# A change to a kernel

A Trainium2 kernel in Tile for eight cores. Each change is traced through the code before it is run; then its result is given, and at the end why.

## The inputs

From the reference program:

~~~python
D_MODEL = 1024
BATCH = 1
SEQ = 1024
DEPTH = 2
N_MIXERS = 2
N_CONV_LAYERS = (DEPTH + 1) // 2
N_ATTN_LAYERS = DEPTH // 2
WIDTH = D_MODEL
N_PROJ = 4
CONV_K = 3
N_DIFF_HEADS = 8
HEAD_DIM = 64
V_DIM = 2 * HEAD_DIM
N_MAPS = 2 * N_DIFF_HEADS
NUM_BUCKETS = 32
MAX_EXACT = NUM_BUCKETS // 2
REL_MAX_DIST = 128
Q_BLOCK = 128
RMS_EPS = 1e-6
kernel_name = "hybrid_shortconv_diffattn_trunk"
_drawn_inputs = setup_float32
def setup_float32(seed: int = 0) -> dict:
    key = jax.random.key(0)
    ks = jax.random.split(key, 13)
    f32 = jnp.float32
    x = jax.random.normal(ks[0], (BATCH, SEQ, D_MODEL), f32)
    norm_g = 1.0 + 0.02 * jax.random.normal(ks[1], (DEPTH, D_MODEL), f32)
    w_in = jax.random.normal(ks[2], (DEPTH, D_MODEL, N_PROJ * WIDTH), f32) * D_MODEL ** -0.5
    w_out = jax.random.normal(ks[3], (DEPTH, WIDTH, D_MODEL), f32) * WIDTH ** -0.5
    conv_w = jax.random.normal(ks[4], (N_CONV_LAYERS, WIDTH, CONV_K), f32) * CONV_K ** -0.5
    lambda_q1 = 0.1 * jax.random.normal(ks[5], (N_ATTN_LAYERS, HEAD_DIM), f32)
    lambda_k1 = 0.1 * jax.random.normal(ks[6], (N_ATTN_LAYERS, HEAD_DIM), f32)
    lambda_q2 = 0.1 * jax.random.normal(ks[7], (N_ATTN_LAYERS, HEAD_DIM), f32)
    lambda_k2 = 0.1 * jax.random.normal(ks[8], (N_ATTN_LAYERS, HEAD_DIM), f32)
    subln_g = 1.0 + 0.02 * jax.random.normal(ks[9], (N_ATTN_LAYERS, V_DIM), f32)
    rel_bias = 0.5 * jax.random.normal(ks[10], (NUM_BUCKETS, N_MAPS), f32)
    final_g = 1.0 + 0.02 * jax.random.normal(ks[11], (D_MODEL,), f32)
    return {"x": x, "norm_g": norm_g, "w_in": w_in, "w_out": w_out, "conv_w": conv_w,
            "lambda_q1": lambda_q1, "lambda_k1": lambda_k1, "lambda_q2": lambda_q2,
            "lambda_k2": lambda_k2, "subln_g": subln_g, "rel_bias": rel_bias,
            "final_g": final_g}
def setup_float32(seed=0):
    import zlib
    import numpy as np
    out = dict(_drawn_inputs(seed))
    spreads = {}
    factors = {'lambda_q1': 64.0,
     'lambda_q2': 3.051,
     'lambda_k2': 4.731,
     'subln_g': 21.768,
     'final_g': 8.003}
    for name, (base, spread) in spreads.items():
        noise = np.random.default_rng([zlib.crc32(name.encode()), seed]).standard_normal(out[name].shape)
        drawn = base * np.exp(spread * noise) if base else spread * noise
        out[name] = __import__('jax').numpy.asarray(drawn.astype(out[name].dtype))
    for name, factor in factors.items():
        out[name] = (out[name] * factor).astype(out[name].dtype)
    return out
def setup_inputs():
    return {k: jnp.asarray(v).astype(jnp.bfloat16) for k, v in setup_float32(0).items()}
~~~

## The kernel

This version passes the check below. Parts that the changes do not touch are left out, as marked.

~~~python
import math
import ml_dtypes
import numpy as np
import concourse.bass as bass
from concourse import mybir
A = mybir.AluOpType
AF = mybir.ActivationFunctionType
AX = mybir.AxisListType.X
BF = mybir.dt.bfloat16
F32 = mybir.dt.float32
W8 = ("core_a", "core_b", "hbm")
CHUNKS = ((0, 4), (4, 8))
NT = 8
EPS = 1e-6
LAMBDA_INIT = 0.8 - 0.6 * math.exp(-0.3)
MASK = -1e30
SYNC = mybir.DependencyInfo(mybir.DependencyClass.Sync, mybir.DependencyReason.DATA)
def input_shard_spec():
    return {
        "x": (None, None, W8),
        "conv_w": (None, W8, None),
        "rel_bias": (None, W8),
    }
def _bucket(d):
    d = np.asarray(d, np.int64)
    ds = np.maximum(d, 1).astype(np.float32)
    large = 16 + (np.log(ds / np.float32(16)) / np.float32(math.log(8)) * np.float32(16)).astype(np.int32)
    return np.where(d < 16, d, np.minimum(large, 31))
def _onehots():
    oh = np.zeros((33, 2, 384), np.float32)
    for x in range(383):
        for j, d in ((0, 255 - x), (1, x - 127)):
            if d < 0:
                oh[32, j, x] = 1.0
            else:
                oh[int(_bucket(d)), j, x] += 1.0
                oh[31, j, x] -= 1.0
    return oh.reshape(33, 768)
class Plan:
    HOP = 0.13
    def __init__(self, banks, start):
        self.tasks, self.banks, self.start, self.parts = {}, banks, start, {}
    def add(self, name, eng, dur, deps, fn, take=None, free=(), lag=0.0, at=0.0, bonus=0.0):
        assert name not in self.tasks, name
        key = name if isinstance(name, str) else " ".join(map(str, name))
        eng = MOVED.get(key, eng)
        if isinstance(dur, dict):
            dur = dur[eng]
        self.tasks[name] = dict(name=name, key=key, eng=eng, dur=dur, deps=list(deps), fn=fn, take=take, free=tuple(free),
                                lag=lag, at=at, bonus=bonus + BONUS.get(key, 0.0))
        return eng
    def split(self, name, keys):
        self.tasks[name]["take"] = (keys[0], len(keys))
        for k in keys:
            self.parts[k] = 1
    def order(self):
        T = self.tasks
        users, prio, left = {n: [] for n in T}, {}, {}
        for t in T.values():
            for d in t["deps"]:
                users[d].append(t["name"])
            for k in t["free"]:
                left[k] = left.get(k, 0) + 1
        wait = {n: len(t["deps"]) for n, t in T.items()}
        topo = [n for n in T if not wait[n]]
        for n in topo:
# ... lines 67 to 76 left out
        ready = {e: [] for e in self.start}
        wait = {n: len(t["deps"]) for n, t in T.items()}
        when = {n: t["at"] for n, t in T.items()}
        for n, t in T.items():
            if not wait[n]:
                ready[t["eng"]].append((when[n], -prio[n], t["key"], n))
        free_at, out, back = dict(self.start), [], []
# ... lines 84 to 125 left out
    def emit(self, fill):
        busy = self.start["PE"]
        for s, n in self.order():
            t = self.tasks[n]
            if t["eng"] == "PE":
                if s - busy > 0.5:
                    fill[0] += int((s - busy) * 0.7 / 0.2625)
                busy = s + t["dur"]
            t["fn"]()
        fill[0] = 0
BONUS = {
# ... lines 137 to 172 left out
MOVED = {}
def kernel(tc, ins, outs):
    nc = tc.nc
    out = outs[0]
    G = [list(range(8))]
    PE, DVE, ACT, POOL, SP = nc.tensor, nc.vector, nc.scalar, nc.gpsimd, nc.sync
    C = len(CHUNKS)
# ... lines 180 to 182 left out
    scr = nc.dram_tensor("bias_scr", [2, 768], BF)
    ET = mybir.EngineType
    with tc.sbuf_pool(name="sb", bufs=1) as sb, tc.sbuf_pool(name="wk", bufs=2) as wk, \
            tc.psum_pool(name="mm", bufs=8) as pmm:
        def mm_tile(name):
            t = pmm.tile([128, 512], F32, name=name, tag="mm")
            if fill[0]:
                n, fill[0] = fill[0], 0
                warm(t[:], n)
            return t
        def warm(dst, n):
            for _ in range(n):
                PE.matmul(dst, lhsT=ones[:, 0:128], rhs=ones[:], start=True, stop=True)
        fill = [0]
        def big_tile(name):
            return mm_tile(name)[:]
        xs = [sb.tile([128, 4, 128], BF, name=f"xs{c}") for c in range(2)]
        def load_xs(c):
            SP.dma_start(out=xs[c][:], in_=ins["x"][0, c * 512:(c + 1) * 512].rearrange("(t p) d -> p t d", p=128))
        cs = sb.tile([128, 2, 128], BF, name="cs")
        cw = sb.tile([128, 3], BF, name="cw")
        ng = sb.tile([128, 1], BF, name="ng")
# ... lines 205 to 207 left out
        ident, flip = cs[:, 0], cs[:, 1]
        pid = SP.partition_id()
        wi = [sb.tile([128, 4, 8, 128], BF, name=f"wi{l}") for l in range(2)]
        wo = [sb.tile([128, 8, 1024], BF, name=f"wo{l}") for l in range(2)]
        def load_wi(l, g):
            wv = ins["w_in"][l].rearrange("(k p) (g c) -> p g k c", p=128, g=4)
            return SP.dma_start(out=wi[l][:, g], in_=wv[:, g, :, bass.ds(pid * 128, 128)])
        def load_wo(l, j):
            wv = ins["w_out"][l].rearrange("(r p) d -> p r d", p=128)
            return SP.dma_start(out=wo[l][:, 2 * j:2 * j + 2], in_=wv[:, 2 * j:2 * j + 2])
        def after(ins_, dep):
            tc.add_manual_dep(ins_.ins, dep.ins.name, SYNC, reason="pace the load")
            return ins_
        SP.dma_start(out=ng[:], in_=ins["norm_g"][0, bass.ds(pid * 128, 128)].unsqueeze(1))
        load_xs(1)
        load_wi(0, 3)
        ones = sb.tile([128, 512], BF, name="ones")
        DVE.memset(ones[:], 1.0)
        mhalf = sb.tile([128, 8], F32, name="mhalf")
        DVE.memset(mhalf[:], -0.5)
        rb = sb.tile([33, 2], BF, name="rb")
        DVE.memset(rb[32:33, :], MASK)
        v0 = sb.tile([128, 2 + NT * 128], BF, name="v0")
        DVE.memset(v0[:, 0:2], 0.0)
        def shared(name, shape, dt=BF):
            return [sb.tile(shape, dt, name=f"{name}{c}") for c in range(2)]
        xall0 = shared("xall0_", [128, 8, 512])
        pall = shared("pall", [128, 8, 4], F32)
        yall = [shared(f"yall{l}_", [128, 8, 64]) for l in range(2)]
        xres = shared("xres", [128, 8, 64])
        xall1 = [shared(f"xall1{h}_", [128, 8, 256]) for h in range(2)]
        fall = [shared(f"fall{h}_", [128, 8, 256]) for h in range(2)]
        allbufs = [t[:] for grp in (xall0, pall, xres, *yall, *xall1, *fall) for t in grp]
        x1b = shared("x1b", [128, 512])
        qT = sb.tile([128, NT * 128], BF, name="qT")
        kT = sb.tile([128, NT * 128], BF, name="kT")
        szT = sb.tile([128, NT * 128], BF, name="szT")
        va = sb.tile([128, NT, 128], BF, name="va")
        y1 = shared("y1", [128, 512])
        hk = sb.tile([128, 2, 256], BF, name="hk")
        nlam = sb.tile([128, 1], F32, name="nlam")
        with tc.collective(replica_groups=G, shared_outs=allbufs, sems=18) as cc, \
                tc.manual_schedule(engines={ET.PE, ET.DVE, ET.Activation, ET.Pool}):
            sems = iter(cc.sems)
            def allgather(dst, src, rows=False):
                s = next(sems)
                pat = "R p f -> S (R p) f" if rows else "R p f -> S p R f"
                inc = cc.remote_dma_broadcast_einops(dst, src, remote_sem=s, repeat=pat)
                cc.wait_inc(s, inc, acquire=[dst])
            def alltoall(dst, src):
                s = next(sems)
                inc = cc.remote_dma_broadcast_einops(dst, src.rearrange("p (s f) -> p s f", s=8), remote_sem=s,
                                                     rearrange="R P S F -> S P R F")
                cc.wait_inc(s, inc, acquire=[dst])
            marks = {}
            def x_stage(c, fill):
                ps = big_tile("xt")
                warm(ps, fill)
                for t in range(4):
                    PE.matmul(ps[:, t * 128:(t + 1) * 128], lhsT=xs[c][:, t], rhs=ident, start=True, stop=True)
                if c == 0:
                    DVE.tensor_copy(ngf[:], ng[:])
                xg = wk.tile([128, 512], BF, name="xg")
                marks["xg", c] = DVE.tensor_scalar(out=xg[:], in0=ps[:], scalar1=ngf[:, 0:1], scalar2=None, op0=A.mult)
                return ps, xg
            def x_square(c):
                sq = wk.tile([128, 4, 128], BF, name="sq")
                ACT.activation(out=sq[:], in_=xs[c][:], func=AF.Square)
                return sq
            def x_sums(c, sq):
                sm = wk.tile([128, 4], F32, name="xsum")
                marks["row", c] = DVE.reduce_sum(out=sm[:], in_=sq[:], axis=AX)
                allgather(pall[c][:], sm[:])
            def x_keep(c, ps):
                xT = wk.tile([128, 512], BF, name="xT")
                ACT.activation(out=xT[:], in_=ps[:], func=AF.Copy)
                return xT
            ngf = sb.tile([128, 1], F32, name="ngf")
            sqA = x_square(0)
            psA, xgA = x_stage(0, 7)
            allgather(xall0[0][:], xgA[:])
            after(load_wi(0, 1), marks["xg", 0])
            x_sums(0, sqA)
# ... lines 291 to 293 left out
            psB, xgB = x_stage(1, 5)
            allgather(xall0[1][:], xgB[:])
            x_sums(1, sqB)
            xTA = x_keep(0, psA)
            xTB = x_keep(1, psB)
            zw = big_tile("warm")
            warm(zw, 5)
            alltoall(xres[0][:], xTA[:])
            alltoall(xres[1][:], xTB[:])
            for j in range(4):
                after(load_wo(0, j), marks["row", 1])
            oh = sb.tile([33, 768], BF, name="oh")
            lam4 = sb.tile([128, 4, 64], BF, name="lam4")
            sg = sb.tile([128, 1], BF, name="sg")
            fgp = sb.tile([128, 512], BF, name="fgp")
            g8 = sb.tile([8, 128], BF, name="g8")
            SP.dma_start(out=g8[:], in_=ins["norm_g"][1].rearrange("(k p) -> k p", k=8))
            SP.dma_start(out=oh[:], in_=ohs[:])
            SP.dma_start(out=rb[0:32, :], in_=ins["rel_bias"][:, :])
            SP.dma_start(out=sg[:], in_=ins["subln_g"].rearrange("o d -> d o"))
            for i, n in enumerate(("lambda_q1", "lambda_k1", "lambda_q2", "lambda_k2")):
                SP.dma_start(out=lam4[:, i], in_=ins[n][:, :].to_broadcast([128, 64]))
            for h in range(2):
                SP.dma_start(out=fgp[h * 64:(h + 1) * 64], in_=ins["final_g"][h * 512:(h + 1) * 512].unsqueeze(0).to_broadcast([64, 512]))
            fold = sb.tile([128, 128], F32, name="fold")
            id2 = sb.tile([128, 64], BF, name="id2")
            DVE.tensor_tensor(out=id2[:], in0=ident[:, 0:64], in1=ident[:, 64:128], op=A.add)
            for h in range(2):
                DVE.tensor_scalar(out=fold[:, h * 64:(h + 1) * 64], in0=id2[:], scalar1=1.0 / 1024.0, scalar2=None, op0=A.mult)
            cdiag = sb.tile([128, 3, 128], BF, name="cdiag")
            cwf = sb.tile([128, 3], F32, name="cwf")
            g1 = sb.tile([128, 8], F32, name="g1")
            sgf = sb.tile([128, 1], F32, name="sgf")
            P = Plan(8, {"PE": 17.0, "DVE": 17.0, "ACT": 17.0, "POOL": 17.0})
            N5 = 0.2625
            X = {}
            def sbt(key, shape, dt=BF, name=None, bufs=None):
                kw = {} if bufs is None else {"bufs": bufs}
                X[key] = wk.tile(shape, dt, name=name or key[0], **kw)
                return X[key]
            def tt(eng, out, a, b, op=A.mult):
                return eng.tensor_tensor(out=out, in0=a, in1=b, op=op)
            def act(out, in_, func=AF.Copy, **kw):
                return ACT.activation(out=out, in_=in_, func=func, **kw)
            def gate0(g, c, dst, ks):
                for k in ks:
                    m = PE.matmul(dst, lhsT=wi[0][:, g, k], rhs=xall0[c][:, k], start=(k == 0), stop=(k == 7))
                return m
            def gate1(g, c, dst, ks):
                d = dst.rearrange("p (r f) -> p r f", r=8)
                for k in ks:
                    xv = xall1[k // 4][c][:].rearrange("p r (k f) -> p r k f", k=4)
                    PE.matmul(d, lhsT=wi[1][:, g, k], rhs=xv[:, :, k % 4], start=(k == 0), stop=(k == 7))
            def gate(name, c, l, g, deps, deps2=(), at=0.0):
                def half(ks):
                    def f():
                        if 0 in ks:
                            X[name, c] = big_tile(name)
                        r = (gate0 if l == 0 else gate1)(g, c, X[name, c], ks)
                        marks[name, c] = r
                    return f
                P.add((name, c), "PE", 4 * N5, deps, half(range(0, 4)), take=((name, c), 1), at=at)
                P.add((name + "'", c), "PE", 4 * N5, [(name, c), *deps2], half(range(4, 8)))
            def move(name, eng, cols, deps, dst, src, free, scale=1.0):
                e = P.add(name, eng, {"ACT": 0.06 + cols * 0.00083, "DVE": 0.13 + cols * 0.00094}, deps, None, free=free)
                if e == "ACT":
                    f = lambda: act(dst(), src(), scale=scale)
                elif scale == 1.0:
                    f = lambda: DVE.tensor_copy(dst(), src())
                else:
                    f = lambda: DVE.tensor_scalar(out=dst(), in0=src(), scalar1=scale, scalar2=None, op0=A.mult)
                P.tasks[name]["fn"] = f
            def rsqrt_own(tag, c, ss_dep, pre):
                def pf():
                    X["pf" + tag, c] = mm_tile("pf")
                    PE.matmul(X["pf" + tag, c][:, 0:1], lhsT=fold[:], rhs=X["ss" + tag, c][:], start=True, stop=True)
                P.add(("pf" + tag, c), "PE", 0.15, [ss_dep], pf, take=(("pf" + tag, c), 1))
                def ms():
                    m = sbt(("oms", c), [128, 1], F32)
                    DVE.tensor_scalar(out=m[:], in0=X["pf" + tag, c][:, 0:1], scalar1=EPS, scalar2=None, op0=A.add)
                P.add(("ms" + tag, c), "DVE", 0.07, [("pf" + tag, c)], ms, free=[("pf" + tag, c)])
                def pw():
                    tt(POOL, sbt(("orn" + tag, c), [128, 1], F32)[:], X["oms", c][:], mhalf[:, 0:1], A.pow)
                P.add(("pw" + tag, c), "POOL", 0.51, [("ms" + tag, c)], pw, lag=0.05)
            def collective(name, c, deps, fn, lag, bonus=0.0):
                P.add((name, c), "POOL", 0.06, deps, fn, lag=lag, bonus=bonus)
            def f_cw():
                DVE.tensor_scalar(out=cwf[:], in0=cw[:], scalar1=0.5, scalar2=None, op0=A.mult)
                for j in range(3):
                    DVE.tensor_scalar(out=cdiag[:, j], in0=ident, scalar1=cwf[:, j:j + 1], scalar2=None, op0=A.mult)
            P.add("cdiag", "DVE", 0.7, [], f_cw, at=17.8)
            def f_pg():
                X["pg"] = mm_tile("pg")
                PE.matmul(X["pg"][:, 0:8], lhsT=g8[:], rhs=ident[0:8, 0:8], start=True, stop=True)
            P.add("pg", "PE", 0.1, [], f_pg, take=("pg", 1), at=34.0)
            P.add("g1", "DVE", 0.08, ["pg"], lambda: DVE.tensor_copy(g1[:], X["pg"][:, 0:8]), free=["pg"])
            def f_pb():
                X["pb"] = mm_tile("pb")
                PE.matmul(X["pb"][0:2, 0:384], lhsT=rb[:], rhs=oh[:, 0:384], start=True, stop=True)
            P.add("pb", "PE", 0.2, [], f_pb, take=("pb", 1), at=34.0)
            def f_gs():
                gs = wk.tile([2, 384], BF, name="gs")
                DVE.tensor_copy(gs[:], X["pb"][0:2, 0:384])
                SP.dma_start(out=scr[:, 0:384], in_=gs[:])
                for m in range(2):
                    SP.dma_start(out=hk[:, m], in_=bass.AP(tensor=scr, offset=m * 768, ap=[[1, 128], [1, 256]]))
            P.add("hk", "DVE", 0.47, ["pb"], f_gs, lag=6.0, free=["pb"])
            def f_lpr():
                tt(DVE, sbt("lpr", [128, 2, 64], F32, "lpr")[:], lam4[:, 0:4:2], lam4[:, 1:4:2])
# ... lines 403 to 407 left out
            P.add("sgf", "DVE", 0.07, [], lambda: DVE.tensor_scalar(
                out=sgf[:], in0=sg[:], scalar1=0.5 * (1.0 - LAMBDA_INIT), scalar2=None, op0=A.mult), at=35.0)
            def layer0(c):
                ax = (17.5, 25.0)[c]
                ar = (17.6, 25.4)[c]
                gate("z0", c, 0, 3, [], at=ax)
                gate("c0", c, 0, 1, [], at=max(ax, 19.7))
                gate("u0", c, 0, 2, [], at=max(ax, 21.2))
                gate("b0", c, 0, 0, [], at=max(ax, 22.7))
                def ms():
                    tot, m = sbt(("tot", c), [128, 4], F32), sbt(("ms", c), [128, 4], F32)
                    DVE.reduce_sum(out=tot[:], in_=pall[c][:].rearrange("p r t -> p t r"), axis=AX)
                    DVE.tensor_scalar(out=m[:], in0=tot[:], scalar1=1.0 / 1024.0, scalar2=EPS, op0=A.mult, op1=A.add)
                P.add(("ms", c), "DVE", 0.35, [], ms, at=ar)
                P.add(("rc", c), "POOL", 1.0, [("ms", c)], lambda: tt(
                    POOL, sbt(("rc", c), [128, 4], F32)[:], X["ms", c][:], mhalf[:, 0:4], A.pow))
                P.add(("dg", c), "DVE", 0.6, [("rc", c)], lambda: tt(
                    DVE, sbt(("dg", c), [128, 4, 128])[:], ident.unsqueeze(1).to_broadcast([128, 4, 128]),
                    X["rc", c][:].unsqueeze(2).to_broadcast([128, 4, 128])))
                def pr():
                    p = X["pr", c] = mm_tile("pr")
                    PE.matmul(p[:], lhsT=ones[:, 0:128], rhs=X["dg", c][:].rearrange("p t f -> p (t f)"), start=True, stop=True)
                P.add(("pr", c), "PE", N5, [("dg", c)], pr, take=(("pr", c), 1))
                P.add(("r1", c), "ACT", 0.48, [("pr", c)], lambda: act(sbt(("r1", c), [128, 512])[:], X["pr", c][:]), free=[("pr", c)])
                P.add(("r2", c), "ACT", 0.48, [("pr", c)], lambda: act(sbt(("r2", c), [128, 512])[:], X["pr", c][:], AF.Square), free=[("pr", c)])
                P.add(("z1", c), "DVE", 0.6, [("r1", c), ("z0'", c)], lambda: tt(
                    DVE, sbt(("z1", c), [128, 512])[:], X["z0", c], X["r1", c][:]), free=[("z0", c)])
                P.add(("th", c), "ACT", 0.52, [("z1", c)], lambda: act(sbt(("th", c), [128, 512])[:], X["z1", c][:], AF.Tanh, scale=0.5))
                P.add(("zr", c), "DVE", 0.34, [("z1", c)], lambda: tt(DVE, sbt(("zr", c), [128, 512])[:], X["z1", c][:], X["r1", c][:]))
                P.add(("t1", c), "DVE", 0.6, [("th", c), ("zr", c)], lambda: DVE.scalar_tensor_tensor(
                    out=sbt(("t1", c), [128, 512])[:], in0=X["th", c][:], scalar=1.0, in1=X["zr", c][:], op0=A.add, op1=A.mult))
                P.add(("c1", c), "DVE", 0.6, [("r2", c), ("c0'", c)], lambda: tt(
                    DVE, sbt(("c1", c), [128, 512])[:], X["c0", c], X["r2", c][:]), free=[("c0", c)])
                o = c * 512
                P.add(("v0", c), "DVE", 0.6, [("c1", c), ("u0'", c)], lambda: tt(
                    DVE, v0[:, o + 2:o + 514], X["u0", c], X["c1", c][:]), free=[("u0", c)])
                def cv():
                    p = X["cv", c] = mm_tile("cv")
                    for j in range(3):
                        PE.matmul(p[:], lhsT=cdiag[:, j], rhs=v0[:, o + j:o + j + 512], start=(j == 0), stop=(j == 2))
                P.add(("cv", c), "PE", 3 * N5, [("v0", c), "cdiag"] + ([("v0", 0)] if c else []), cv, take=(("cv", c), 1))
                P.add(("m0", c), "DVE", 0.6, [("cv", c), ("t1", c)], lambda: tt(
                    DVE, sbt(("m0", c), [128, 512])[:], X["cv", c][:], X["t1", c][:]), free=[("cv", c)])
                def fy():
                    y = tt(DVE, sbt(("y0", c), [128, 512])[:], X["b0", c], X["m0", c][:])
                    for g in ((0, 1, 2), (3,))[c]:
                        after(load_wi(1, g), y)
                P.add(("y0", c), "DVE", 0.6, [("m0", c), ("b0'", c)], fy, free=[("b0", c)])
                collective("a2a0", c, [("y0", c)], lambda: alltoall(yall[0][c][:], X["y0", c][:]), (3.0, 2.0)[c])
            def out_proj(l, c, deps, at=0.0):
                def mm():
                    ps = X["o", l, c] = big_tile("o")
                    if l == 0:
                        for j in range(4):
                            for h in range(2):
                                PE.matmul(ps[h * 64:(h + 1) * 64, j * 128:(j + 1) * 128], lhsT=xres[c][:, h * 4 + j], rhs=ident,
                                          start=(j == 0), stop=False)
                    else:
                        PE.matmul(ps, lhsT=ident, rhs=x1b[c][:], start=True, stop=False)
                    for k in range(8):
                        for h in range(2):
                            PE.matmul(ps[h * 64:(h + 1) * 64, :], lhsT=yall[l][c][:, k], rhs=wo[l][:, k, h * 512:(h + 1) * 512],
                                      start=False, stop=(k == 7))
                P.add(("o", l, c), "PE", 2.5, deps, mm, take=(("o", l, c), 1), at=at)
                def sq():
                    s = sbt(("ss%d" % l, c), [128, 1], F32)
                    act(sbt("osq", [128, 512], BF, "osq")[:], X["o", l, c], AF.Square, accum_out=s[:])
                P.add(("sq", l, c), "ACT", 0.6, [("o", l, c)], sq, free=[("o", l, c)])
                rsqrt_own(str(l), c, ("sq", l, c), None)
            def next_x(c):
                move(("x1", c), "DVE", 512, [("o", 0, c)], lambda: x1b[c][:], lambda: X["o", 0, c], free=[("o", 0, c)])
                P.add(("odg", c), "DVE", 0.17, [("pw0", c)], lambda: DVE.tensor_scalar(
                    out=sbt(("odg", c), [128, 128])[:], in0=ident, scalar1=X["orn0", c][:, 0:1], scalar2=None, op0=A.mult))
                def xt():
                    pt = X["xt", c] = mm_tile("x1t")
                    for j in range(4):
                        PE.matmul(pt[:, j * 128:(j + 1) * 128], lhsT=x1b[c][:, j * 128:(j + 1) * 128], rhs=X["odg", c][:], start=True, stop=True)
                P.add(("xt", c), "PE", 0.27, [("x1", c), ("odg", c)], xt, take=(("xt", c), 1))
                def xg():
                    g = sbt(("xg1", c), [128, 8, 64])
                    m = DVE.tensor_tensor(out=g[:].rearrange("p (h j) f -> p j h f", h=2),
                                          in0=X["xt", c][:].rearrange("p (j h f) -> p j h f", j=4, h=2),
                                          in1=g1[:].rearrange("p (h j) -> p j h", h=2).unsqueeze(3).to_broadcast([128, 4, 2, 64]),
                                          op=A.mult)
                    if c == 1:
                        for j in range(4):
                            after(load_wo(1, j), m)
                P.add(("xg", c), "DVE", 0.6, [("xt", c), "g1"], xg, free=[("xt", c)])
                for h in range(2):
                    P.add(("ag1", c, h), "POOL", 0.06, [("xg", c)] + [("ag1", c, 0)] * h, lambda h=h: allgather(
                        xall1[h][c][:], X["xg1", c][:, 4 * h:4 * h + 4].rearrange("p k f -> p (k f)")), lag=(2.3, 3.75)[h])
            def proj1(c):
                sl = slice(c * 512, (c + 1) * 512)
                gate("q", c, 1, 0, [("ag1", c, 0)], [("ag1", c, 1)])
                gate("k", c, 1, 1, [("ag1", c, 0)], [("ag1", c, 1)])
                gate("z", c, 1, 3, [("ag1", c, 0)], [("ag1", c, 1)])
                move(("qe", c), "ACT", 512, [("q'", c)], lambda: qT[:, sl], lambda: X["q", c], free=[("q", c)], scale=0.125)
                move(("ke", c), ("DVE", "ACT")[c], 512, [("k'", c)], lambda: kT[:, sl], lambda: X["k", c], free=[("k", c)])
                P.add(("tz", c), "ACT", 0.48, [("z'", c)], lambda: act(sbt(("tz", c), [128, 512])[:], X["z", c], AF.Tanh, scale=0.5), free=[("z", c)])
                P.add(("sz", c), "DVE", 0.6, [("tz", c)], lambda: DVE.scalar_tensor_tensor(
                    out=szT[:, sl], in0=X["tz", c][:], scalar=1.0, in1=X["z", c], op0=A.add, op1=A.mult), free=[("z", c)])
                def v(h2):
                    def f():
                        if h2 == 0:
                            X["v", c] = big_tile("v")
                        for t in range(2 * h2, 2 * h2 + 2):
                            for k in range(8):
                                for h in range(2):
                                    PE.matmul(X["v", c][h * 64:(h + 1) * 64, t * 128:(t + 1) * 128],
                                              lhsT=xall1[k // 4][c][:, 2 * t + h, (k % 4) * 64:(k % 4 + 1) * 64], rhs=wi[1][:, 2, k],
                                              start=(k == 0), stop=(k == 7))
                    return f
                P.add(("v", c), "PE", 1.1, [("ag1", c, 1)], v(0), take=(("v", c), 1))
                P.add(("v'", c), "PE", 1.1, [("v", c)], v(1))
                move(("ve", c), "ACT", 512, [("v'", c)], lambda: va[:, 4 * c:4 * c + 4],
                     lambda: X["v", c].rearrange("p (t f) -> p t f", t=4), free=[("v", c)])
            def attn(t):
                c, i = divmod(t, 4)
                kw = (t + 1) * 128
                qk = [("qe", c)] + [("ke", j) for j in range(c + 1)] + ["hk"]
                nb = (t + 4) // 4
                def scores(ms):
                    def f():
                        tiles = {(m, b): big_tile("sp") for m in ms for b in range(nb)}
                        for (m, b), x in tiles.items():
                            X["sp", t, m, b] = x
                        sbt(("nm", t), [128, 2], F32, "nm", 4)
                        sbt(("sm", t), [128, 2], F32, "sm", 4)
                        if nb == 2:
                            sbt(("nb", t), [128, 2, 2], F32, "nb", 4)
                            sbt(("sb", t), [128, 2, 2], F32, "sb", 4)
                        for b in range(nb):
                            b0, b1 = b * 512, min(b * 512 + 512, kw)
                            lo = max(b0, (t - 1) * 128)
                            for m in ms:
                                p = slice(m * 64, m * 64 + 64)
                                PE.matmul(tiles[m, b][:, 0:b1 - b0], lhsT=qT[p, t * 128:(t + 1) * 128], rhs=kT[p, b0:b1],
                                          start=True, stop=(lo >= b1))
                            if lo < b1:
                                for m in ms:
                                    PE.matmul(tiles[m, b][:, lo - b0:b1 - b0], lhsT=flip, rhs=hk[:, m, lo - (t - 1) * 128:b1 - (t - 1) * 128],
                                              start=False, stop=True)
                    return f
                def exp(m, b):
                    def f():
                        if ("p", t, m) not in X:
                            sbt(("p", t, m), [128, 1024], BF, f"p{m}", 6)
                        b0, b1 = b * 512, min(b * 512 + 512, kw)
                        s = X["sm", t][:, m:m + 1] if nb == 1 else X["sb", t][:, b, m:m + 1]
                        act(X["p", t, m][:, b0:b1], X["sp", t, m, b][:, 0:b1 - b0], AF.Exp, bias=X["nm", t][:, m:m + 1], accum_out=s)
                    return f
                def mx(m, b):
                    def f():
                        w = min(512, kw - b * 512)
                        o = X["nm", t][:, m:m + 1] if nb == 1 else X["nb", t][:, b, m:m + 1]
                        DVE.tensor_reduce(out=o, in_=X["sp", t, m, b][:, 0:w], axis=AX, op=A.max, negate=True)
                    return f
# ... lines 565 to 578 left out
                def rr():
                    DVE.reciprocal(sbt(("rr", t), [128, 2], F32, "rr", 4)[:], X["sm", t][:])
# ... lines 581 to 589 left out
                    def mix(b=b, n=n):
                        pa = X["pa", t, b] = mm_tile("pa")
                        if ("aT", t) not in X:
                            sbt(("aT", t), [128, 1024], BF, "aT", 4)
                        for j in range(n):
                            d, sl = pa[:, j * 128:(j + 1) * 128], slice((b + j) * 128, (b + j + 1) * 128)
                            PE.matmul(d, lhsT=X["p", t, 0][:, sl], rhs=ident, start=True, stop=False)
                            PE.matmul(d, lhsT=X["p", t, 1][:, sl], rhs=ident, start=False, stop=True)
# ... lines 598 to 601 left out
                def av():
                    po = X["po", t] = mm_tile("po")
                    for k in range(t + 1):
                        PE.matmul(po[:, 0:128], lhsT=X["aT", t][:, k * 128:(k + 1) * 128], rhs=va[:, k], start=(k == 0), stop=(k == t))
                P.add(("av", t), "PE", (t + 1) * N5 / 4, evs + [("ve", j) for j in range(c + 1)], av, take=(("po", t), 1))
                def sq():
                    act(sbt("jk", [128, 128], BF, "jk")[:], X["po", t][:, 0:128], AF.Square, scale=X["rr", t][:, 0:1],
                        accum_out=sbt(("as", t), [128, 1], F32, "ass", 4)[:])
                P.add(("sa", t), "ACT", 0.35, [("av", t)], sq)
                P.add(("na", t), "DVE", 0.07, [("sa", t)], lambda: DVE.tensor_scalar(
                    out=sbt(("am", t), [128, 1], F32, "ams", 4)[:], in0=X["as", t][:], scalar1=1.0 / 128.0, scalar2=EPS, op0=A.mult, op1=A.add))
                P.add(("pw", t), "POOL", 0.51, [("na", t)], lambda: tt(
                    POOL, sbt(("rn", t), [128, 1], F32, "arn", 4)[:], X["am", t][:], mhalf[:, 0:1], A.pow))
                P.add(("ob", t), "DVE", 0.32, [("pw", t)], lambda: DVE.tensor_scalar(
                    out=sbt(("ob", t), [128, 128], BF, "ob", 4)[:], in0=X["po", t][:, 0:128], scalar1=X["rr", t][:, 0:1],
                    scalar2=X["rn", t][:, 0:1], op0=A.mult, op1=A.mult), free=[("po", t)])
                def ot():
                    pt = X["ot", t] = pmm.tile([128, 1024], BF, name="ot", tag="mm")
                    PE.transpose(pt[:, 0:128], X["ob", t][:], ident)
                P.add(("ot", t), "PE", 0.1, [("ob", t)], ot, take=(("ot", t), 1))
                P.add(("yt", t), "DVE", 0.27, [("ot", t), ("sz", c), "sgf"], lambda: DVE.scalar_tensor_tensor(
                    out=y1[c][:, i * 128:(i + 1) * 128], in0=X["ot", t][:, 0:128], scalar=sgf[:, 0:1],
                    in1=szT[:, t * 128:(t + 1) * 128], op0=A.mult, op1=A.mult), free=[("ot", t)])
            def finish(c):
                P.add(("fo", c), "DVE", 0.66, [("pw1", c)], lambda: DVE.scalar_tensor_tensor(
                    out=sbt(("fo", c), [128, 512])[:], in0=X["o", 1, c], scalar=X["orn1", c][:, 0:1], in1=fgp[:],
                    op0=A.mult, op1=A.mult), free=[("o", 1, c)])
                def send():
                    for h in range(2):
                        allgather(fall[h][c][:], X["fo", c][:, h * 256:(h + 1) * 256])
                    for h in range(2):
                        for q in range(2):
                            o = q * 512 + h * 256
                            SP.dma_start(out=out[0, c * 512:(c + 1) * 512, o:o + 256].rearrange("(r p) d -> p r d", r=8),
                                         in_=fall[h][c][q * 64:(q + 1) * 64])
                collective("agf", c, [("fo", c)], send, (8.0, 3.0)[c])
            for c in range(2):
                layer0(c)
                out_proj(0, c, [("a2a0", c)], at=33.2)
                next_x(c)
                proj1(c)
            for t in range(NT):
                attn(t)
            for c in range(2):
                collective("a2a1", c, [("yt", 4 * c + i) for i in range(4)], lambda c=c: alltoall(yall[1][c][:], y1[c][:]), 2.0)
                out_proj(1, c, [("a2a1", c)], at=66.0)
                finish(c)
            P.emit(fill)
~~~

## The check

Each version is built for the chip and then run in the instruction-level simulator with its race detector on. The run must end, and the outputs must be finite and agree with the reference within bounds. A version can fail by a data race, a semaphore race, a deadlock, NaN or inf, wrong values, a read of memory that it has not written, or a refusal by the build. The simulator fills memory that was never written with NaN and refuses most reads of bytes that still belong to an earlier tile. Tile gives a tile its slot at its first write; tiles of one tag take their slots in the order in which the code first writes them, while other ready work may be reordered; a deadlock over slots is found when the kernel is built. The race detector takes semaphore waits and drains, with what follows from them, as order. Queue order serves between TensorE's matmuls and transposes, except in the row-tile case below; on another engine it does not order a compute instruction's write after an earlier compute instruction's read, whatever the distance. It also counts as data races, when nothing orders them, two engines on one PSUM bank and 32-partition quadrant, reads included; two matmuls from different row tiles of one tiling mode into one bank and quadrant; and two Pool instructions in which different Q7 cores both read or both write the same 16 partitions, the cores being counted from each operand's start partition. A wait on an engine's compute instruction covers its earlier compute instructions. Most reads of SBUF or PSUM bytes last written under another tensor's name are refused, padding included.

## Change 1, to the kernel above

~~~diff
--- before.py
+++ after.py
@@ -11,6 +11,7 @@
 W8 = ("core_a", "core_b", "hbm")
 CHUNKS = ((0, 4), (4, 8))
 NT = 8
+SUBS = ((0, 0, 1), (1, 0, 2), (1, 1, 2))
 EPS = 1e-6
 LAMBDA_INIT = 0.8 - 0.6 * math.exp(-0.3)
 MASK = -1e30
@@ -233,20 +234,21 @@
             return [sb.tile(shape, dt, name=f"{name}{c}") for c in range(2)]
         xall0 = shared("xall0_", [128, 8, 512])
         pall = shared("pall", [128, 8, 4], F32)
-        yall = [shared(f"yall{l}_", [128, 8, 64]) for l in range(2)]
+        yall0 = shared("yall0_", [128, 8, 64])
+        yall1 = [sb.tile([128, 8, 64 // n], BF, name=f"yall1_{s}") for s, (c, b, n) in enumerate(SUBS)]
         xres = shared("xres", [128, 8, 64])
         xall1 = [shared(f"xall1{h}_", [128, 8, 256]) for h in range(2)]
         fall = [shared(f"fall{h}_", [128, 8, 256]) for h in range(2)]
-        allbufs = [t[:] for grp in (xall0, pall, xres, *yall, *xall1, *fall) for t in grp]
+        allbufs = [t[:] for grp in (xall0, pall, xres, yall0, yall1, *xall1, *fall) for t in grp]
         x1b = shared("x1b", [128, 512])
         qT = sb.tile([128, NT * 128], BF, name="qT")
         kT = sb.tile([128, NT * 128], BF, name="kT")
         szT = sb.tile([128, NT * 128], BF, name="szT")
         va = sb.tile([128, NT, 128], BF, name="va")
-        y1 = shared("y1", [128, 512])
+        y1 = [sb.tile([128, 512 // n], BF, name=f"y1_{s}") for s, (c, b, n) in enumerate(SUBS)]
         hk = sb.tile([128, 2, 256], BF, name="hk")
         nlam = sb.tile([128, 1], F32, name="nlam")
-        with tc.collective(replica_groups=G, shared_outs=allbufs, sems=18) as cc, \
+        with tc.collective(replica_groups=G, shared_outs=allbufs, sems=19) as cc, \
                 tc.manual_schedule(engines={ET.PE, ET.DVE, ET.Activation, ET.Pool}):
             sems = iter(cc.sems)
             def allgather(dst, src, rows=False):
@@ -280,8 +282,12 @@
                 allgather(pall[c][:], sm[:])
             def x_keep(c, ps):
                 xT = wk.tile([128, 512], BF, name="xT")
-                ACT.activation(out=xT[:], in_=ps[:], func=AF.Copy)
+                ACT.activation(out=by_owner(xT[:], c), in_=by_token(ps[:], c), func=AF.Copy)
                 return xT
+            def by_token(ap, c):
+                return ap if c == 0 else ap.rearrange("p (b s f) -> p b s f", b=2, s=8)
+            def by_owner(ap, c):
+                return ap if c == 0 else ap.rearrange("p (s b f) -> p b s f", b=2, s=8)
             ngf = sb.tile([128, 1], F32, name="ngf")
             sqA = x_square(0)
             psA, xgA = x_stage(0, 7)
@@ -305,7 +311,7 @@
             oh = sb.tile([33, 768], BF, name="oh")
             lam4 = sb.tile([128, 4, 64], BF, name="lam4")
             sg = sb.tile([128, 1], BF, name="sg")
-            fgp = sb.tile([128, 512], BF, name="fgp")
+            fgp = {n: sb.tile([128, 512 // n], BF, name=f"fgp{n}") for n in (1, 2)}
             g8 = sb.tile([8, 128], BF, name="g8")
             SP.dma_start(out=g8[:], in_=ins["norm_g"][1].rearrange("(k p) -> k p", k=8))
             SP.dma_start(out=oh[:], in_=ohs[:])
@@ -313,18 +319,23 @@
             SP.dma_start(out=sg[:], in_=ins["subln_g"].rearrange("o d -> d o"))
             for i, n in enumerate(("lambda_q1", "lambda_k1", "lambda_q2", "lambda_k2")):
                 SP.dma_start(out=lam4[:, i], in_=ins[n][:, :].to_broadcast([128, 64]))
-            for h in range(2):
-                SP.dma_start(out=fgp[h * 64:(h + 1) * 64], in_=ins["final_g"][h * 512:(h + 1) * 512].unsqueeze(0).to_broadcast([64, 512]))
-            fold = sb.tile([128, 128], F32, name="fold")
+            for n, g in fgp.items():
+                f, w = 64 // n, 512 // n
+                for q in range(2 * n):
+                    SP.dma_start(out=g[q * f:(q + 1) * f], in_=ins["final_g"][q * w:(q + 1) * w].unsqueeze(0).to_broadcast([f, w]))
+            folds = {n: sb.tile([128, 128], F32, name=f"fold{n}") for n in (1, 2)}
             id2 = sb.tile([128, 64], BF, name="id2")
+            id4 = sb.tile([128, 32], BF, name="id4")
             DVE.tensor_tensor(out=id2[:], in0=ident[:, 0:64], in1=ident[:, 64:128], op=A.add)
-            for h in range(2):
-                DVE.tensor_scalar(out=fold[:, h * 64:(h + 1) * 64], in0=id2[:], scalar1=1.0 / 1024.0, scalar2=None, op0=A.mult)
+            DVE.tensor_tensor(out=id4[:], in0=id2[:, 0:32], in1=id2[:, 32:64], op=A.add)
+            for n, m in ((1, id2), (2, id4)):
+                DVE.tensor_scalar(out=folds[n][:].rearrange("p (q f) -> p q f", q=2 * n), in0=m[:].unsqueeze(1).to_broadcast([128, 2 * n, 64 // n]),
+                                  scalar1=1.0 / 1024.0, scalar2=None, op0=A.mult)
             cdiag = sb.tile([128, 3, 128], BF, name="cdiag")
             cwf = sb.tile([128, 3], F32, name="cwf")
             g1 = sb.tile([128, 8], F32, name="g1")
             sgf = sb.tile([128, 1], F32, name="sgf")
-            P = Plan(8, {"PE": 17.0, "DVE": 17.0, "ACT": 17.0, "POOL": 17.0})
+            P = Plan(8, {"PE": 17.0, "DVE": 17.0, "ACT": 17.0, "POOL": 17.0, "DMA": 17.0})
             N5 = 0.2625
             X = {}
             def sbt(key, shape, dt=BF, name=None, bufs=None):
@@ -340,10 +351,14 @@
                     m = PE.matmul(dst, lhsT=wi[0][:, g, k], rhs=xall0[c][:, k], start=(k == 0), stop=(k == 7))
                 return m
             def gate1(g, c, dst, ks):
-                d = dst.rearrange("p (r f) -> p r f", r=8)
                 for k in ks:
-                    xv = xall1[k // 4][c][:].rearrange("p r (k f) -> p r k f", k=4)
-                    PE.matmul(d, lhsT=wi[1][:, g, k], rhs=xv[:, :, k % 4], start=(k == 0), stop=(k == 7))
+                    if c == 0:
+                        d = dst.rearrange("p (r f) -> p r f", r=8)
+                        xv = xall1[k // 4][c][:].rearrange("p r (k f) -> p r k f", k=4)[:, :, k % 4]
+                    else:
+                        d = dst.rearrange("p (b r f) -> p b r f", b=2, r=8)
+                        xv = xall1[k // 4][c][:].rearrange("p r (k b f) -> p k b r f", k=4, b=2)[:, k % 4]
+                    PE.matmul(d, lhsT=wi[1][:, g, k], rhs=xv, start=(k == 0), stop=(k == 7))
             def gate(name, c, l, g, deps, deps2=(), at=0.0):
                 def half(ks):
                     def f():
@@ -366,7 +381,7 @@
             def rsqrt_own(tag, c, ss_dep, pre):
                 def pf():
                     X["pf" + tag, c] = mm_tile("pf")
-                    PE.matmul(X["pf" + tag, c][:, 0:1], lhsT=fold[:], rhs=X["ss" + tag, c][:], start=True, stop=True)
+                    PE.matmul(X["pf" + tag, c][:, 0:1], lhsT=pre[:], rhs=X["ss" + tag, c][:], start=True, stop=True)
                 P.add(("pf" + tag, c), "PE", 0.15, [ss_dep], pf, take=(("pf" + tag, c), 1))
                 def ms():
                     m = sbt(("oms", c), [128, 1], F32)
@@ -449,31 +464,42 @@
                 P.add(("m0", c), "DVE", 0.6, [("cv", c), ("t1", c)], lambda: tt(
                     DVE, sbt(("m0", c), [128, 512])[:], X["cv", c][:], X["t1", c][:]), free=[("cv", c)])
                 def fy():
-                    y = tt(DVE, sbt(("y0", c), [128, 512])[:], X["b0", c], X["m0", c][:])
+                    y = tt(DVE, by_owner(sbt(("y0", c), [128, 512])[:], c), by_token(X["b0", c], c), by_token(X["m0", c][:], c))
                     for g in ((0, 1, 2), (3,))[c]:
                         after(load_wi(1, g), y)
                 P.add(("y0", c), "DVE", 0.6, [("m0", c), ("b0'", c)], fy, free=[("b0", c)])
-                collective("a2a0", c, [("y0", c)], lambda: alltoall(yall[0][c][:], X["y0", c][:]), (3.0, 2.0)[c])
-            def out_proj(l, c, deps, at=0.0):
+                collective("a2a0", c, [("y0", c)], lambda: alltoall(yall0[c][:], X["y0", c][:]), (3.0, 2.0)[c])
+            def out_proj(l, c, deps, at=0.0, sub=None):
+                s = c if l == 0 else sub
+                c, b, n = (c, 0, 1) if l == 0 else SUBS[sub]
+                Q, F = 2 * n, 64 // n
+                W = 1024 // Q
                 def mm():
-                    ps = X["o", l, c] = big_tile("o")
+                    ps = X["o", l, s] = big_tile("o")[:, 0:W]
                     if l == 0:
                         for j in range(4):
                             for h in range(2):
                                 PE.matmul(ps[h * 64:(h + 1) * 64, j * 128:(j + 1) * 128], lhsT=xres[c][:, h * 4 + j], rhs=ident,
                                           start=(j == 0), stop=False)
+                    elif n == 1:
+                        PE.matmul(ps, lhsT=ident, rhs=x1b[c][:], start=True, stop=False)
                     else:
-                        PE.matmul(ps, lhsT=ident, rhs=x1b[c][:], start=True, stop=False)
+                        for q in range(4):
+                            r = (q // 2) * 64 + b * 32
+                            PE.matmul(ps[q * 32:(q + 1) * 32, :], lhsT=ident[:, r:r + 32],
+                                      rhs=x1b[c][:, (q % 2) * 256:(q % 2 + 1) * 256], start=True, stop=False,
+                                      tile_position=(0, q * 32))
+                    ya = yall0[c] if l == 0 else yall1[s]
                     for k in range(8):
-                        for h in range(2):
-                            PE.matmul(ps[h * 64:(h + 1) * 64, :], lhsT=yall[l][c][:, k], rhs=wo[l][:, k, h * 512:(h + 1) * 512],
+                        for q in range(Q):
+                            PE.matmul(ps[q * F:(q + 1) * F, :], lhsT=ya[:, k], rhs=wo[l][:, k, q * W:(q + 1) * W],
                                       start=False, stop=(k == 7))
-                P.add(("o", l, c), "PE", 2.5, deps, mm, take=(("o", l, c), 1), at=at)
+                P.add(("o", l, s), "PE", 2.5 / n, deps, mm, take=(("o", l, s), 1), at=at)
                 def sq():
-                    s = sbt(("ss%d" % l, c), [128, 1], F32)
-                    act(sbt("osq", [128, 512], BF, "osq")[:], X["o", l, c], AF.Square, accum_out=s[:])
-                P.add(("sq", l, c), "ACT", 0.6, [("o", l, c)], sq, free=[("o", l, c)])
-                rsqrt_own(str(l), c, ("sq", l, c), None)
+                    a = sbt(("ss%d" % l, s), [128, 1], F32)
+                    act(sbt("osq", [128, 512], BF, "osq")[:, 0:W], X["o", l, s], AF.Square, accum_out=a[:])
+                P.add(("sq", l, s), "ACT", 0.2 + 0.4 / n, [("o", l, s)], sq, free=[("o", l, s)])
+                rsqrt_own(str(l), s, ("sq", l, s), folds[n])
             def next_x(c):
                 move(("x1", c), "DVE", 512, [("o", 0, c)], lambda: x1b[c][:], lambda: X["o", 0, c], free=[("o", 0, c)])
                 P.add(("odg", c), "DVE", 0.17, [("pw0", c)], lambda: DVE.tensor_scalar(
@@ -495,12 +521,13 @@
                 P.add(("xg", c), "DVE", 0.6, [("xt", c), "g1"], xg, free=[("xt", c)])
                 for h in range(2):
                     P.add(("ag1", c, h), "POOL", 0.06, [("xg", c)] + [("ag1", c, 0)] * h, lambda h=h: allgather(
-                        xall1[h][c][:], X["xg1", c][:, 4 * h:4 * h + 4].rearrange("p k f -> p (k f)")), lag=(2.3, 3.75)[h])
+                        xall1[h][c][:], X["xg1", c][:, 4 * h:4 * h + 4].rearrange("p k f -> p (k f)")))
+                    P.add(("agd1", c, h), "DMA", 1.46, [("ag1", c, h)], lambda: None, lag=0.8)
             def proj1(c):
                 sl = slice(c * 512, (c + 1) * 512)
-                gate("q", c, 1, 0, [("ag1", c, 0)], [("ag1", c, 1)])
-                gate("k", c, 1, 1, [("ag1", c, 0)], [("ag1", c, 1)])
-                gate("z", c, 1, 3, [("ag1", c, 0)], [("ag1", c, 1)])
+                gate("q", c, 1, 0, [("agd1", c, 0)], [("agd1", c, 1)])
+                gate("k", c, 1, 1, [("agd1", c, 0)], [("agd1", c, 1)])
+                gate("z", c, 1, 3, [("agd1", c, 0)], [("agd1", c, 1)])
                 move(("qe", c), "ACT", 512, [("q'", c)], lambda: qT[:, sl], lambda: X["q", c], free=[("q", c)], scale=0.125)
                 move(("ke", c), ("DVE", "ACT")[c], 512, [("k'", c)], lambda: kT[:, sl], lambda: X["k", c], free=[("k", c)])
                 P.add(("tz", c), "ACT", 0.48, [("z'", c)], lambda: act(sbt(("tz", c), [128, 512])[:], X["z", c], AF.Tanh, scale=0.5), free=[("z", c)])
@@ -512,17 +539,24 @@
                             X["v", c] = big_tile("v")
                         for t in range(2 * h2, 2 * h2 + 2):
                             for k in range(8):
+                                if c == 1:
+                                    b, j = divmod(t, 2)
+                                    xv = xall1[k // 4][c][:].rearrange("p r (k b f) -> p k b r f", k=4, b=2)
+                                    PE.matmul(X["v", c][:, t * 128:(t + 1) * 128], lhsT=xv[:, k % 4, b, 4 * j:4 * j + 4],
+                                              rhs=wi[1][:, 2, k], start=(k == 0), stop=(k == 7))
+                                    continue
                                 for h in range(2):
                                     PE.matmul(X["v", c][h * 64:(h + 1) * 64, t * 128:(t + 1) * 128],
                                               lhsT=xall1[k // 4][c][:, 2 * t + h, (k % 4) * 64:(k % 4 + 1) * 64], rhs=wi[1][:, 2, k],
                                               start=(k == 0), stop=(k == 7))
                     return f
-                P.add(("v", c), "PE", 1.1, [("ag1", c, 1)], v(0), take=(("v", c), 1))
+                P.add(("v", c), "PE", 1.1, [("agd1", c, 1)], v(0), take=(("v", c), 1))
                 P.add(("v'", c), "PE", 1.1, [("v", c)], v(1))
                 move(("ve", c), "ACT", 512, [("v'", c)], lambda: va[:, 4 * c:4 * c + 4],
                      lambda: X["v", c].rearrange("p (t f) -> p t f", t=4), free=[("v", c)])
             def attn(t):
-                c, i = divmod(t, 4)
+                c = t // 4
+                s, j = next((s, t % (4 // n)) for s, (e, b, n) in enumerate(SUBS) if e == c and (t % 4) // (4 // n) == b)
                 kw = (t + 1) * 128
                 qk = [("qe", c)] + [("ke", j) for j in range(c + 1)] + ["hk"]
                 nb = (t + 4) // 4
@@ -620,21 +654,26 @@
                     PE.transpose(pt[:, 0:128], X["ob", t][:], ident)
                 P.add(("ot", t), "PE", 0.1, [("ob", t)], ot, take=(("ot", t), 1))
                 P.add(("yt", t), "DVE", 0.27, [("ot", t), ("sz", c), "sgf"], lambda: DVE.scalar_tensor_tensor(
-                    out=y1[c][:, i * 128:(i + 1) * 128], in0=X["ot", t][:, 0:128], scalar=sgf[:, 0:1],
+                    out=y1[s][:, j * 128:(j + 1) * 128], in0=X["ot", t][:, 0:128], scalar=sgf[:, 0:1],
                     in1=szT[:, t * 128:(t + 1) * 128], op0=A.mult, op1=A.mult), free=[("ot", t)])
-            def finish(c):
-                P.add(("fo", c), "DVE", 0.66, [("pw1", c)], lambda: DVE.scalar_tensor_tensor(
-                    out=sbt(("fo", c), [128, 512])[:], in0=X["o", 1, c], scalar=X["orn1", c][:, 0:1], in1=fgp[:],
-                    op0=A.mult, op1=A.mult), free=[("o", 1, c)])
-                def send():
-                    for h in range(2):
-                        allgather(fall[h][c][:], X["fo", c][:, h * 256:(h + 1) * 256])
-                    for h in range(2):
-                        for q in range(2):
-                            o = q * 512 + h * 256
-                            SP.dma_start(out=out[0, c * 512:(c + 1) * 512, o:o + 256].rearrange("(r p) d -> p r d", r=8),
-                                         in_=fall[h][c][q * 64:(q + 1) * 64])
-                collective("agf", c, [("fo", c)], send, (8.0, 3.0)[c])
+            def finish(s):
+                c, b, n = SUBS[s]
+                W = 512 // n
+                P.add(("fo", s), "DVE", 0.13 + 0.53 / n, [("pw1", s)], lambda: DVE.scalar_tensor_tensor(
+                    out=sbt(("fo", s), [128, W])[:], in0=X["o", 1, s], scalar=X["orn1", s][:, 0:1], in1=fgp[n][:],
+                    op0=A.mult, op1=A.mult), free=[("o", 1, s)])
+                bufs = (fall[0][0], fall[1][0]) if n == 1 else (fall[b][1],)
+                for h, buf in enumerate(bufs):
+                    P.add(("agf", s, h), "POOL", 0.06, [("fo", s)], lambda h=h, buf=buf: allgather(
+                        buf[:], X["fo", s][:, h * 256:(h + 1) * 256]))
+                    P.add(("agd", s, h), "DMA", 1.46, [("agf", s, h)], lambda: None, lag=1.0)
+                    def store(h=h, buf=buf):
+                        f = 64 // n
+                        tok = out[0, c * 512 + b * 256:c * 512 + b * 256 + 512 // n]
+                        for q in range(2 * n):
+                            o = q * W + h * 256
+                            SP.dma_start(out=tok[:, o:o + 256].rearrange("(r p) d -> p r d", r=8), in_=buf[q * f:(q + 1) * f])
+                    P.add(("st", s, h), "DMA", 1.6, [("agd", s, h)] + [("st", s, 0)] * h, store, lag=2.0)
             for c in range(2):
                 layer0(c)
                 out_proj(0, c, [("a2a0", c)], at=33.2)
@@ -642,8 +681,11 @@
                 proj1(c)
             for t in range(NT):
                 attn(t)
-            for c in range(2):
-                collective("a2a1", c, [("yt", 4 * c + i) for i in range(4)], lambda c=c: alltoall(yall[1][c][:], y1[c][:]), 2.0)
-                out_proj(1, c, [("a2a1", c)], at=66.0)
-                finish(c)
+            for s, (c, b, n) in enumerate(SUBS):
+                k = 4 // n
+                P.add(("a2a1", s), "POOL", 0.06, [("yt", 4 * c + b * k + i) for i in range(k)],
+                      lambda s=s: alltoall(yall1[s][:], y1[s][:]))
+                P.add(("a2d1", s), "DMA", 0.3, [("a2a1", s)], lambda: None, lag=1.6)
+                out_proj(1, c, [("a2d1", s)], at=66.0, sub=s)
+                finish(s)
             P.emit(fill)
~~~

### Trace

1. Inventory, in diff order.
   - `SUBS` names three units: chunk 0 whole, and chunk 1 in two halves.
   - `yall` becomes `yall0` (two [128,8,64]) and `yall1` ([128,8,64], [128,8,32], [128,8,32]). `y1` becomes widths 512, 256, 256. `sems` goes 18 to 19.
   - `x_keep` and `fy` write chunk 1 through `by_owner`/`by_token`.
   - `fgp` and `fold` become pairs. `id4` is new, and the Plan gets a "DMA" row.
   - `gate1` and `v` take new xall1 views for c=1.
   - `out_proj` works per unit, with four 32-partition column tiles for n=2.
   - `next_x`, `finish` and the final loop split sends, modelled delays and stores. `attn` writes `y1[s]`.

2. Are there enough semaphores? Each allgather or alltoall takes one `next(sems)`. pall 2, xall0 2, xres 2, a2a0 2, ag1 4 make 12. a2a1 gives 3, for 15. agf gives two for s=0 and one each for s=1 and s=2, for 19. The number matches, and no semaphore serves two transfers.

3. Does chunk 1's token order survive layer 0? `by_token` reads column b*256+s*32+f. `by_owner` writes column s*64+b*32+f. The alltoall cuts at 64, so owner s holds tokens s*32+f and 256+s*32+f at local positions f and 32+f. `xT` and `y0` use the same pair, so xres and yall0 agree. First trip b=0,s=0,f=0 gives 0 to 0; middle b=1,s=3,f=5 gives 357 to 229; last 511 to 511. Both helpers are defined before `x_keep` is called. The output has three free dims, as the existing `xg` tensor_tensor already has, and every SBUF operand starts at partition 0.

4. Does `gate1` undo this order? `xall1` holds [r, k, 64 local tokens]. For c=1, `"p r (k b f) -> p k b r f"` indexed at k%4 gives [128,2,8,32], and `d` is [128,2,8,32]. Column b*256+r*32+f is the actual token. Strides are 32, 256, 1 and the last element lies in row r=7. 512 fp32 columns fill one bank.

5. Does `v` pick the right 128 tokens? t=0: b=0, j=0, r 0..3, tokens 0..127. t=2: b=1, j=0, tokens 256..383. t=3: r 4..7 of b=1, tokens 384..511. The stationary operand is [128,4,32], 128 columns, and the SBUF page of the Trainium skill describes an operand as step and count pairs, so two free dims encode. Each t finishes its eight k before the next `start`, so a cleared bank bit harms no open sum. All are K=128, one row tile.

6. `attn` indexing: t=0..3 gives s=0, j=t; t=4,5 gives s=1, j=0,1; t=6,7 gives s=2, j=0,1. The last write is `y1[2][:, 128:256]`, within width 256. Each alltoall waits for all its `yt`: 0..3, 4..5, 6..7. Whether a left-out line of `attn` uses the removed `i` or rebinds `s` or `j` is not printed.

7. `out_proj` for s=1: Q=4, F=32, W=256. The seeds for q=0..3 use ident columns r = 0, 0, 64, 64; for s=2 they use 32, 32, 96, 96. The right sides are x1b columns 0:256, 256:512, 0:256, 256:512. x1b holds dimension half h on partitions h*64.., so q covers dimensions q*256..q*256+255 of block b. This agrees with `wo[:, k, q*W:(q+1)*W]`. `start=True` comes once per quadrant, and the PSUM page has the clear limited to bank × written quadrants, so the four seeds do not disturb one another. Column tiles may share a bank, and every matmul here has 128 rows, so no two come from different row tiles.

8. Is the output at partition 96 legal? The seed states `tile_position=(0, q * 32)`. The following loop omits it, though `ps[96:128]` has the same shape. The TensorE page requires the tile position to match the operands' starts, at 0/32/64/96, so the position itself is legal. The unchanged 64-partition form shows an output at 64 with the argument omitted. What the builder infers at 96 is not printed. The asymmetry is a real refusal risk, not a demonstrated one.

9. Norm: id2 is one where p%64 = f. id4 adds the halves, so one where p%32 = f, and fold2 repeats it four times. `pf` therefore sums the four partitions of one token, each holding 256 squares. The scale 1/1024 is right. `accum_out` covers only `0:W`, which the matmuls wrote. Both folds are fully written on DVE before PE reads them through Tile's dependencies.

10. Tail: fgp[2] puts final_g[q*256..] on partitions q*32. `fo` is [128,256], and `X["fo", s][:, 0:256]` goes to fall[0][1] for s=1 and fall[1][1] for s=2. Stores read `buf[q*32:(q+1)*32]`, [32,8,256], into 256 token rows at c*512+b*256. The last range ends at row 1024 and column 1024. For s=0 the formula reduces to the old one. Every fall buffer has one allgather and its own semaphore.

11. Slots: tags "fo", "orn1", "ss1" and "oms" in `wk` have two slots and now a third layer-1 use. fo[2] takes fo[0]'s slot after the two s=0 sends. Could fo[2] be emitted before those sends? s=0 needs only t=0..3, while s=2 needs `yt` 6 and 7, so a cyclic emission would need a large inversion. The lines of `order` that choose are partly left out. PSUM release is unchanged: `sq` and `fo` both list ("o",1,s).

12. Do the removed `lag` values remove waits? The "DMA" tasks with `lambda: None` emit nothing; they only shape emission. The real order is still `cc.wait_inc(s, inc, acquire=[dst])` inside each allgather and alltoall, and each store follows its agf in dependency. Added SBUF is small: fold2 512 bytes, fgp2 512, id4 64.

13. Weighing: no printed line gives a race, an unwritten read or a wrong index. The riskiest new access is the four-way column-tiled accumulation ending at partition 96; its legality rests on the 0/32/64/96 rule, and its bits on the per-quadrant clear. The omitted `tile_position` is the leading alternative, as a build refusal, followed by the three-use slots. The forecast is a pass with clear reservation.

Verdict before the run: it passes the check (chance of passing: 56 in 100).

### Result

The version was refused by the build.

~~~text
AssertionError: matmul: the stationary operand (lhsT) lowers to [[2048, 128], [256, 4], [1, 32]], which must be a [K, M] pattern with exactly one free dimension (got 3 dims including the partition dim); slice or rearrange lhsT so its free dims merge (the compiler back end: "RHS AP can only have one free dimension")
~~~

## Trying a fix

The build refuses a stationary operand lowered to `[[2048, 128], [256, 4], [1, 32]]`. This is `lhsT=xv[:, k % 4, b, 4 * j:4 * j + 4]` in `v`. A partition of `xall1[h][1]` holds 8*256 = 2048 elements. Four values of `r` step by 256, and each supplies only 32 contiguous columns, so the two free dims cannot merge. The new c == 1 branch of `v` set it off; step 5 of the trace wrongly accepted the two dims. `gate1` reads a similar view, but as `rhs`, and the other printed `lhsT` slices have one free dim. A repair must give each stationary load one run while keeping token order: one matmul per `r`, 32 columns wide, into partitions q*32. Regrouping the gathered buffer instead would need copies or another send layout.

~~~diff
--- before.py
+++ after.py
@@ -542,7 +542,9 @@
                                 if c == 1:
                                     b, j = divmod(t, 2)
-                                    xv = xall1[k // 4][c][:].rearrange("p r (k b f) -> p k b r f", k=4, b=2)
-                                    PE.matmul(X["v", c][:, t * 128:(t + 1) * 128], lhsT=xv[:, k % 4, b, 4 * j:4 * j + 4],
-                                              rhs=wi[1][:, 2, k], start=(k == 0), stop=(k == 7))
+                                    o = (k % 4) * 64 + b * 32
+                                    for q in range(4):
+                                        PE.matmul(X["v", c][q * 32:(q + 1) * 32, t * 128:(t + 1) * 128],
+                                                  lhsT=xall1[k // 4][c][:, 4 * j + q, o:o + 32], rhs=wi[1][:, 2, k],
+                                                  start=(k == 0), stop=(k == 7), tile_position=(0, q * 32))
                                     continue
                                 for h in range(2):
~~~

Each `lhsT` is now a single run of 32 elements, and partition q*32+f of tile t receives token t*128+q*32+f. Each quadrant is started once per t and finishes its eight k before the next start; all operands use 128 rows, so no row tiles differ. The new risk is the output at partition 96, named explicitly here. The `out_proj` loop still leaves `tile_position` out at 96 and may be the next refusal, hidden so far; that weighs most against a pass. Chance of passing: 62 in 100.

The patched version passed the check.

The pass confirms that the two-dim stationary slice was the fault; the patch cures it, though the patched version was not run on a chip. It also settles the forecast's doubt: the `out_proj` loop, still without `tile_position`, is accepted at partition 96. Whether the new matmuls need that argument is not tested. The patch gives up the single 128-column matmul per k, issuing four; no other printed place needs mending.

## Why change 1 failed

The deciding rule comes from the builder's own assertion: without a DoubleRow `perf_mode`, the free dims of a matmul's stationary operand have to merge into one. Before the change the slice in `v`, `2 * t + h` with one run of 64 columns, kept to a single r and so had one free dim for both chunks. The c=0 branch still does.

On a chip. The build refuses this version, so no program exists and nothing reaches a chip.

The trace in hindsight. Step 5 went wrong. It said "so two free dims encode", resting on the SBUF page's general description of an operand as step and count pairs. That an engine operand can hold several dims in general does not show that a matmul's stationary operand may. Step 4's view with three free dims is the moving operand, and the patched version passes with it.

The printed code held a warning: the c=0 branch of `v` issues two matmuls per k, one per r, through `for h in range(2)`, and the other printed stationary operands have one free dim. Code alone suggests the limit; the builder's check states it.

Step 8 put the refusal risk on the omitted `tile_position`. The patched version leaves that loop as it was and passes, so the omission was no fault. Step 13's forecast of a pass was wrong: its list of risks leaves out the stationary operand of `v`.

To carry over. When a change gives a matmul a new view as its `lhsT`, write out the stationary operand's step and count pairs and check that its free dims merge into one; a view acceptable as the moving operand does not show this.
